# A change to a kernel

A Trainium2 kernel in Tile. Each change is traced through the code before it is run; then its result is given, and at the end why.

## The inputs

From the reference program:

~~~python
D_MODEL = 1024
BATCH = 1
SEQ = 2048
DEPTH = 1
D_MIX = 2 * D_MODEL
D_ATT = D_MIX // 2
ATT_HEAD_DIM = 64
ATT_HEADS = D_ATT // ATT_HEAD_DIM
ATT_STEPS = 128
DILATIONS = (1, 4, 16)
D_SSM = D_MIX - D_ATT
SSM_HEAD_DIM = 64
SSM_HEADS = D_SSM // SSM_HEAD_DIM
SSM_GROUPS = 2
SSM_STATE = 128
CONV_WIDTH = 4
CHUNK = 128
D_CONV = D_SSM + 2 * SSM_GROUPS * SSM_STATE
D_IN_PROJ = 4 * D_ATT + D_SSM + D_CONV + SSM_HEADS
SPLITS = (D_ATT, 2 * D_ATT, 3 * D_ATT, 4 * D_ATT, 4 * D_ATT + D_SSM, 4 * D_ATT + D_SSM + D_CONV)
NORM_EPS = 1e-5
kernel_name = 'hybrid_dilated_attn_ssd_block'
_drawn_inputs = setup_inputs
def setup_inputs(seed: int = 0) -> dict:
    key = jax.random.key(seed)
    ks = jax.random.split(key, 14)
    beta = (8.0 * DEPTH) ** -0.25
    f32 = jnp.float32
    x = jax.random.normal(ks[0], (BATCH, SEQ, D_MODEL), f32)
    col_scale = np.ones((D_IN_PROJ,), np.float32)
    col_scale[2 * D_ATT:3 * D_ATT] = beta
    col_scale[4 * D_ATT + D_SSM:4 * D_ATT + 2 * D_SSM] = beta
    w_in = jax.random.normal(ks[1], (DEPTH, D_MODEL, D_IN_PROJ), f32) * (D_MODEL ** -0.5) * jnp.asarray(col_scale)
    conv_w = jax.random.normal(ks[2], (DEPTH, CONV_WIDTH, D_CONV), f32) * (CONV_WIDTH ** -0.5)
    conv_b = 0.02 * jax.random.normal(ks[3], (DEPTH, D_CONV), f32)
    dt0 = jnp.exp(jax.random.uniform(ks[4], (DEPTH, SSM_HEADS), f32, math.log(1e-3), math.log(1e-1)))
    dt_bias = dt0 + jnp.log(-jnp.expm1(-dt0))
    a_log = jnp.log(jax.random.uniform(ks[5], (DEPTH, SSM_HEADS), f32, 1.0, 16.0))
    d_skip = 1.0 + 0.1 * jax.random.normal(ks[6], (DEPTH, SSM_HEADS), f32)
    att_norm_g = 1.0 + 0.1 * jax.random.normal(ks[7], (DEPTH, D_ATT), f32)
    ssm_norm_g = 1.0 + 0.1 * jax.random.normal(ks[8], (DEPTH, D_SSM), f32)
    w_out = jax.random.normal(ks[9], (DEPTH, D_MIX, D_MODEL), f32) * (D_MIX ** -0.5) * beta
    ln_g = 1.0 + 0.1 * jax.random.normal(ks[10], (DEPTH, D_MODEL), f32)
    ln_b = 0.02 * jax.random.normal(ks[11], (DEPTH, D_MODEL), f32)
    return {'x': x, 'w_in': w_in, 'conv_w': conv_w, 'conv_b': conv_b, 'dt_bias': dt_bias,
            'a_log': a_log, 'd_skip': d_skip, 'att_norm_g': att_norm_g, 'ssm_norm_g': ssm_norm_g,
            'w_out': w_out, 'ln_g': ln_g, 'ln_b': ln_b}
def setup_inputs(seed=0):
    import zlib
    import numpy as np
    out = dict(_drawn_inputs(seed))
    spreads = {}
    factors = {'conv_b': 3.806, 'ln_b': 2.849, 'd_skip': 2.683}
    for name, (base, spread) in spreads.items():
        noise = np.random.default_rng([zlib.crc32(name.encode()), seed]).standard_normal(out[name].shape)
        drawn = base * np.exp(spread * noise) if base else spread * noise
        out[name] = __import__('jax').numpy.asarray(drawn.astype(out[name].dtype))
    for name, factor in factors.items():
        out[name] = (out[name] * factor).astype(out[name].dtype)
    return out
~~~

## The kernel

This version passes the check below. Parts that the changes do not touch are left out, as marked.

~~~python
from contextlib import ExitStack
import numpy as np
import concourse.bass as bass
import concourse.tile as tile
from concourse import mybir
from concourse._compat import with_exitstack
F32 = mybir.dt.float32
F32R = mybir.dt.float32r
AF = mybir.ActivationFunctionType
OP = mybir.AluOpType
PSUM = bass.MemoryType.PSUM
DRAM = bass.MemoryType.DRAM
S = 2048
D = 1024
NR = 16
NJ = 128
# ... lines 17 to 22 left out
def hybrid_layer(ctx, tc, xb, xc, w52, wv, wdt, convw, convb, dtb, alog, dskp, gcol, wout,
                 lng, lnb, tabs, cst, out):
    nc = tc.nc
    def dap(t, off, ap):
        return bass.AP(tensor=t.tensor, offset=t.offset + off, ap=ap)
# ... lines 28 to 34 left out
    d_za = [dtile(f"d_za{i}", [128, S]) for i in range(8)]
    d_v = [dtile(f"d_v{d}", [16, 128, D]) for d in range(2)]
# ... lines 37 to 47 left out
    d_st = [dtile(f"d_st{i}", [3, 4, S]) for i in range(8)]
    d_wd = [dtile(f"d_wd{i}", [3, 2, S]) for i in range(8)]
    ident = consts.tile([128, 128], F32, name="ident")
    one = consts.tile([128, 1], F32, name="one")
# ... lines 52 to 56 left out
    with ExitStack() as c1:
# ... lines 58 to 61 left out
        def home(nm, x, dt=F32R):
            return tp.tile([128, 4, 512], dt, name=f"T{nm}{x}")
        wp = c1.enter_context(tc.tile_pool(name="wp", bufs=1, reuse_waits="tile"))
        ev = c1.enter_context(tc.tile_pool(name="ev", bufs=6, reuse_waits="tile"))
        late = c1.enter_context(tc.tile_pool(name="late", bufs=1))
        sd, H = None, None
        later, count = {}, [0]
        def after(n, f):
            later.setdefault(count[0] + n, []).append(f)
# ... lines 71 to 86 left out
            def load(self, nm, queue, ks=(0, 1, 2, 3), n=4):
                src = xb[self.p, self.BLOCK[nm]]
                few = nm == "R12" and not self.wide
                if few:
                    n = 1
                    if ks[0] == 0:
                        self.tiles()
                elif ks[0] == 0:
                    self.r[nm] = home(*self.place[nm], F32)
                for k in ks[::n]:
                    t = self.r["X"][k] if few else self.r[nm][:, k:k + n].rearrange("p k t -> p (k t)")
                    queue.dma_start(t, src[:, 512 * k:512 * (k + n)])
            def at(self, nm, s):
                return self.r["X"][s.start] if nm == "X" else self.r[nm][:, s]
# ... lines 101 to 126 left out
            def step(self, n, ks=(0, 1, 2, 3)):
                f, *a = self.steps[n]
                place = a.pop() if isinstance(a[-1], tuple) else None
                if place:
                    getattr(self, f)(*a, ks, place)
                else:
                    getattr(self, f)(*a, ks)
        def column_load(q, ct0, ct1, queue, part=False):
            def load(nm, ct, h):
                q[nm] = wp.tile([128, 4, 128], F32, name="wr", bufs=7)
                queue.dma_start(q[nm], w52[ct][:, 4 * h:4 * h + 4, :])
            def first():
                if not part:
                    q["S1"] = wp.tile([128, 4, 128], F32, name="wr", bufs=7)
# ... lines 141 to 143 left out
        def wide_load(q, s, pool):
            def load(nm, queue, ks=(0, 1, 2, 3)):
                ci, kh = int(nm[1]) - 1, int(nm[2]) - 1
                if ks[0] == 0:
                    q[nm] = pool.tile([128, 4, 256], F32, name=nm) if nm != "A12" else wp.tile([128, 4, 256], F32, name="w4")
                a, b = ks[0], ks[-1] + 1
                queue.dma_start(q[nm][:, a:b].rearrange("p k c -> p (k c)"), wv[s, ci, kh][:, 256 * a:256 * b])
            q["S1"] = pool.tile([128, 4, 256], F32, name="S1")
            return load
        class Slots:
            def __init__(self, wide):
                self.wide, self.t, self.two = wide, {}, {}
            def __getitem__(self, i):
                if i not in self.t:
# ... lines 158 to 161 left out
                    else:
                        j, x = (i // 2, i % 2) if i < 4 else (2, i - 5)
                        if j not in self.two:
                            self.two[j] = wp.tile([128, 2, 2, 4, 128], F32R, name="w", bufs=3)
# ... lines 166 to 168 left out
        def column_side(W, q, save, low=nc.gpsimd):
            tt = lambda o, a, b, op=OP.subtract: nc.vector.tensor_tensor(q[o], q[a], q[b], op=op)
            def two(i, nm, ks=(0, 1, 2, 3)):
                s = slice(ks[0], ks[-1] + 1)
                h, l, r = W[i][:, 0, s], W[i][:, 1, s], q[nm][:, s]
                nc.scalar.copy(h, r)
                low.tensor_tensor(l, r, h.bitcast(F32), op=OP.subtract)
                if ks[-1] == 3:
                    save(i, W[i])
            def sums():
                tt("S1", "A21", "A22", OP.add)
                tt("A21", "A11", "A21")
            def third():
                tt("A12", "A12", "A11")
                two(3, "A11")
            return two, [lambda: two(0, "A11"), sums, lambda: two(1, "S1"), lambda: two(2, "A12"),
                         lambda: tt("A11", "S1", "A11"), third,
                         lambda: two(4, "A12"), lambda: two(5, "A22"), lambda: two(6, "A21")]
        def column_reload(W, u, q):
            def step(i):
                t = W[i]
                if i in SUMS:
                    nc.gpsimd.dma_start(t.rearrange("p a k c -> p (a k c)"), d_wc[u, i])
                else:
                    nm = {0: "A11", 2: "A12", 5: "A22"}[i]
                    nc.scalar.copy(t[:, 0], q[nm])
                    nc.gpsimd.tensor_tensor(t[:, 1], q[nm], t[:, 0].bitcast(F32), op=OP.subtract)
            return [lambda i=i: step(i) for i in range(7)]
        def wide_reload(W, s):
            def step(i):
                nc.gpsimd.dma_start(W[i].rearrange("p a k c -> p (a k c)"), d_wv[s, i])
# ... lines 200 to 204 left out
        def products(W, fin, to=None):
            def mm(ps, i, start=True):
                w, (th, tl) = W[i], T[LEFT[i]]
                for k in range(4):
                    nc.tensor.matmul(ps, w[:, 0, k], th[:, k], start=start and k == 0, stop=False,
                                     skip_group_check=not start)
                    nc.tensor.matmul(ps, w[:, 0, k], tl[:, k], start=False, stop=False,
                                     skip_group_check=not start)
                    nc.tensor.matmul(ps, w[:, 1, k], th[:, k], start=False, stop=(k == 3),
                                     skip_group_check=not start)
# ... lines 215 to 244 left out
        def wide_products(W, fin, ramp=False, more=lambda nm: None):
            def mm(ps, i, start=True):
                w, (th, tl) = W[i], T[LEFT[i]]
                order = [(r, k) for r in range(4) for k in range(4)]
                if ramp and i < 4:
                    order.sort(key=lambda x: x[1])
                for r, k in order:
                    o, t = ps[r // 2][:, 256 * (r % 2):256 * (r % 2) + 256], slice(r * NJ, r * NJ + NJ)
                    for j in range(3):
                        nc.tensor.matmul(o, (th, tl)[j == 1][:, k, t], w[:, int(j == 2), k],
                                         start=start and r % 2 == k == j == 0, stop=(k == 3 and j == 2),
                                         skip_group_check=True)
                return ps
# ... lines 258 to 264 left out
            def first():
# ... lines 266 to 294 left out
            def f(ci, q, b, e):
                for x in range(2):
                    nc.sync.dma_start(dap(d_v[0], 4 * (8 * p + 4 * q + 2 * b + x) * D + 512 * s + 256 * ci,
                                          [[64 * D, 32], [D, 4], [1, 256]]), e[:, 256 * x:256 * x + 256])
            return f
        def steps_of(p, pool, wd):
# ... lines 301 to 313 left out
            def turn():
# ... lines 315 to 319 left out
                add = lambda o, a, b: nc.vector.tensor_tensor(o, a, b, op=OP.add)
# ... lines 321 to 330 left out
        def wout_load(pool, j):
# ... lines 332 to 334 left out
            after(3, lambda: split_w(e, hf, raw, pool.tile([128, 2, 512], F32R, name="wot", bufs=4)))
        def fin_z(p, i):
            def f(ci, q, e):
                nc.scalar.activation(e, e, AF.Silu)
                s = 512 * (2 * p + q)
                nc.sync.dma_start(d_za[i + ci][:, s:s + 512], e)
            return f
        def fin_qk(p, i, to):
            def f(ci, q, e):
                s = 512 * (2 * p + q)
                nc.sync.dma_start(to[i + ci][:, s:s + 512], e)
# ... lines 346 to 348 left out
            def f(ci, q, e):
                nc.scalar.activation(t[:, :, ci, 4 * q:4 * q + 4].rearrange("p n r j -> p r n j"),
                                     e.rearrange("p (r n j) -> p r n j", r=4, j=8), AF.Silu)
                if (ci, q) == (1, 0):
                    nc.sync.dma_start(dap(d_zs[i // 4], 256 * p + i % 4 * 64,
                                          [[512, 128], [128 * 512, 16], [1, 128]]),
                                      t.rearrange("p n c r j -> p n (c r j)"))
            return f
        def fin_u(i):
            def f(ci, q, e):
                nc.sync.dma_start(d_cu[i + ci][:, q], e)
# ... lines 360 to 368 left out
            def f(ci, q, e):
                nc.vector.tensor_copy(U[ci][:, 1 + q, 1:NJ], U[ci][:, 17 + q, 0:NJ - 1])
                if (ci, q) in ((1, 0), (0, 1)):
                    for n, g in conv_steps(U[ci], i + ci):
                        after(n + (3 if i == 10 else 5) * ci, g)
            return f
        def conv_steps(U, i):
            acc, out = {}, []
            def first(c):
                acc[c] = ss.tile([128, 512], F32, name="ss")
                nc.scalar.activation(acc[c], U[:, 4 * c:4 * c + 4, :].rearrange("p s j -> p (s j)"), AF.Copy,
                                     scale=cw[:, i, 0:1])
# ... lines 381 to 383 left out
            def last(c):
                if c == 0:
                    out.append(cp.tile([128, 16, NR, 8], F32, name="co", bufs=1))
# ... lines 387 to 407 left out
        def decays(dp):
# ... lines 409 to 452 left out
            cs = late.tile([128, 16, 16], F32, name="wdr")
# ... lines 454 to 483 left out
        def ssd1(A):
# ... lines 485 to 499 left out
            for h in range(8):
                nc.scalar.activation(mt[:, h, :], csb[:, h, :], AF.Relu, scale=-1.0,
                                     bias=cs[:, n, 8 * g + h:8 * g + h + 1])
# ... lines 503 to 568 left out
        layout = [Slots(x[0] == "v") for _, x in jobs]
        units = [(n, g) for n in range(16) for g in range(2)]
        spots = [7 * 26 + 2 + 4 * i if i < 13 else 7 * 36 + 4 * (i - 13) for i in range(32)]
        SSD, U2, Un, Q = {}, None, None, {}
        def ssd_plan():
# ... lines 574 to 577 left out
            def load(i):
                SSD[i] = ssd_load(*units[i])
# ... lines 580 to 585 left out
        def keep_wide(s):
            return lambda i, t: nc.sync.dma_start(d_wv[s, i], t.rearrange("p a k c -> p (a k c)").bitcast(F32))
        def keep_sums(u):
            def f(i, t):
                if u is not None and i in SUMS:
                    nc.sync.dma_start(d_wc[u, i], t.rearrange("p a k c -> p (a k c)").bitcast(F32))
# ... lines 592 to 608 left out
        def prepare(m):
            ph, (kind, i) = jobs[m + 1]
            wide_now = jobs[m][1][0] == "v"
            W, q = layout[m + 1], Q.setdefault(m + 1, {})
            if kind == "v":
                if ph == 1 and i == 1:
                    two, fs = column_side(W, q, keep_wide(1))
                    times = (4, 4, 5, 6, 6, 7, 8, 9, 10)
                else:
                    fs, times = wide_reload(W, i), (2, 4, 6, 7, 8, 9, 10)
            elif ph == 2:
                fs = column_reload(W, rest.index((kind, i)), q)
                times = (4, 4, 5, 5, 6, 6, 7) if wide_now else (1, 2, 3, 4, 5, 7, 8)
            else:
                u = rest.index((kind, i)) if ph == 1 and (kind, i) in rest else None
                two, fs = column_side(W, q, keep_sums(u), nc.gpsimd if m else nc.vector)
                times = (4, 5, 5, 6, 6, 7, 7, 8, 9) if wide_now else (1, 2 + (m == 1), 3 + (m == 1), 3, 4, 5, 6, 7, 8)
            for t, f in zip(times, fs):
                after(t, f)
        MORE = {0: {n: (n,) for n in ("B11", "T1", "B21", "B22")}, 11: {n: (n,) for n in ("B11", "T1", "B21", "B22")}}
        E = mybir.EngineType
        cps, sub = ExitStack(), ExitStack()
        cp = cps.enter_context(tc.tile_pool(name="cpa", bufs=1, side="right", reuse_waits="tile"))
        with tc.manual_schedule(engines={E.PE, E.DVE, E.Activation, E.Pool}):
            tok = Tokens(0, ("T3", "h"))
# ... lines 634 to 645 stand in the diff
            tok.step("B11", (0,))
# ... lines 647 to 666 stand in the diff
            nc.sync.dma_start(cw, convw)
            cb = late.tile([128, 12], F32, name="cb")
            nc.sync.dma_start(cb, convb)
            dsk = late.tile([128, 8], F32, name="dsk")
            nc.sync.dma_start(dsk, dskp)
            dts = late.tile([128, 16, 16], F32, name="dts")
# ... lines 673 to 685 stand in the diff
                later.setdefault(254 + 5 * j, []).append(lambda j=j: copy_v(1, j))
            for j in range(32):
                later.setdefault(8 + 27 * j // 16, []).append(lambda j=j: wout_load(wo, j))
            for m, (ph, (kind, i)) in enumerate(jobs):
                p = ph % 2
                if m + 1 < len(jobs):
                    prepare(m)
                    if jobs[m + 1][0] != ph:
                        tok = Tokens(jobs[m + 1][0] % 2)
                        for t, nm in ((0, "R12"), (1, "R11"), (3, "R22"), (5, "R21")):
                            after(t, lambda nm=nm, k=tok: k.load(nm, nc.gpsimd))
                        for t, n in ((3, "B11"), (4, "T1r"), (5, "T1"), (6, "T2r"), (6, "T3r"), (7, "B21"), (7, "B22"),
                                     (8, "T2"), (9, "T4r"), (9, "T4"), (10, "T3")):
                            after(t, lambda n=n, k=tok: k.step(n))
                ask(m, 1, nc.scalar)
                ask(m, 2, nc.scalar)
                if kind == "v":
                    if m == 11:
                        dt = steps_of(1, vr, wdr)
                        after(5, dt[1])
                        dps = decays(vr)
                        after(6, lambda: next(dps, None))
# ... lines 708 to 739 left out
                if m == 10:
                    sub.close()
                    cps.close()
                    vr = sub.enter_context(tc.tile_pool(name="vr2", bufs=1, side="right", reuse_waits="tile"))
                if m == 12:
                    sub.close()
                    cp = cps.enter_context(tc.tile_pool(name="cpb", bufs=1, side="right", reuse_waits="tile"))
            while any(later.values()):
                flush()
    with ExitStack() as c2:
        qk = [c2.enter_context(tc.tile_pool(name=f"qk{i}", bufs=1, side="right", reuse_waits="tile")) for i in range(2)]
        stp = c2.enter_context(tc.tile_pool(name="stp", bufs=2, side="right", reuse_waits="tile"))
        cm_ = c2.enter_context(tc.tile_pool(name="cm", bufs=1, side="right", reuse_waits="tile"))
        psN = c2.enter_context(tc.tile_pool(name="psN", bufs=1, space=PSUM, reuse_waits="tile"))
        io = c2.enter_context(tc.tile_pool(name="io", bufs=1, reuse_waits="tile"))
        psS = c2.enter_context(tc.tile_pool(name="psS", bufs=4, space=PSUM, reuse_waits="tile"))
        psT = c2.enter_context(tc.tile_pool(name="psT", bufs=2, space=PSUM, reuse_waits="tile"))
        f2 = lambda a: a.rearrange("p r j -> p (r j)")
        f4 = lambda a: a.rearrange("p a b j -> p (a b j)")
        def load_pair(pr):
            A = {"pr": pr, "num": [], "tab": {}, "v": {}, "vs": {}}
            A["st"] = stp.tile([128, 192], F32, name="st")
            return A
        def load_x(A, x):
            t = qk[A["pr"] % 2].tile([128, NR, NJ], F32, name=x)
            nc.gpsimd.dma_start(f2(t), (d_q if x == "q" else d_k)[A["pr"]])
            A[x] = {0: t} if x == "q" else t
        def load_tab(A, d, queue=nc.sync):
            pr = A["pr"]
# ... lines 769 to 782 stand in the diff
            if d == 0:
                c = kh * 16 + blk
            elif d == 1:
                c = 64 + blk // 4 * 16 + kh * 4 + blk % 4
            else:
                c = 128 + kh * 16 + blk
            return A["st"][:, c:c + 1]
        def first(d, qd, b):
            return d == 0 or qd == 0 and (d == 1 or b == 0)
        def permute(A, d):
            src, t = A["q"][0], io.tile([128, 16, 128], F32, name="ex", bufs=3)
# ... lines 794 to 804 left out
        def cols(d, qd, half, i):
            w = 128 if first(d, qd, 2 * i + half) else 192
            return slice(384 - w, 384) if i else slice(0, w)
        def keys(A, d, qd, bq, h, a):
            k, f = A["k"][64 * h:64 * h + 64], first(d, qd, bq)
            if d == 0:
                return k[:, 4 * qd + bq, :]
            w = 16 if d == 1 else 4
            j = 2 * w * (qd if d == 1 else 4 * qd + bq)
            lo, hi = (j, j + 2 * w) if f else (j + w * (a - 2), j + w * (a + 1))
            k = k[:, 4 * bq:4 * bq + 4, lo:hi] if d == 1 else k[:, :, lo:hi]
            return k.rearrange("p r (c j) -> p c r j", j=4)
        def scores(A, d, qd, half):
            P = io.tile([128, 2, 512], F32, name="P", bufs=3)
            tab = A["tab"][d]
            sp = [psS.tile([128, 512], F32, name="S") for h in range(2)]
            for i in range(2):
                blk, cs = 4 * qd + 2 * i + half, cols(d, qd, half, i)
                for h in range(2):
                    for a in range(2):
                        o, kv = sp[h][64 * a:64 * a + 64, cs], keys(A, d, qd, 2 * i + half, h, a)
                        if d:
                            o = o.rearrange("p (c r j) -> p c r j", r=kv.shape[2], j=4)
                        nc.tensor.matmul(o, A["q"][d][64 * h:64 * h + 64, blk, 64 * a:64 * a + 64], kv,
                                         start=True, stop=True)
            for h in range(2):
                for i in range(2):
                    blk, cs = 4 * qd + 2 * i + half, cols(d, qd, half, i)
                    t = tab[:, h, 0:128] if cs.stop - cs.start == 128 else tab[:, h, 128:320]
                    nc.vector.tensor_tensor_reduce(P[:, h, cs], sp[h][:, cs], t, -0.125, 3.0e38, OP.add, OP.min,
                                                   accum_out=stat(A, 0, d, h, blk))
            for h in range(2):
                for i in range(2):
                    blk, cs = 4 * qd + 2 * i + half, cols(d, qd, half, i)
                    p = P[:, h, cs]
                    nc.scalar.activation(p, p, AF.Exp, bias=stat(A, 0, d, h, blk), scale=-1.0,
                                         accum_out=stat(A, 1, d, h, blk))
            return P
        def warm(A):
            ps = psT.tile([128, 512], F32, name="T")
            x = A["k"]
            for n in range(2):
                nc.tensor.matmul(ps, x[:, 0, :], x[:, 4:8, :].rearrange("p r j -> p (r j)"), start=True, stop=True)
        def transposes(d, qd, half, P):
            tp = psT.tile([128, 2, 2, 128], F32, name="T")
            for h in range(2):
                for i in range(2):
                    nc.tensor.transpose(tp[:, h, i], P[:, h, 256 * i:256 * i + 128], ident)
            pt = io.tile([128, 2, 2, 128], F32, name="PT", bufs=4)
            nc.vector.tensor_copy(pt, tp)
            new = [i for i in range(2) if not first(d, qd, 2 * i + half)]
            if not new:
                return pt, None
            tc_ = psT.tile([128, 2, 2, 128], F32, name="T")
            for h in range(2):
                nc.tensor.transpose(tc_[:, 0, h], P[:, h, 128:256], ident)
            pc = io.tile([128, 2, 128], F32, name="PC", bufs=2)
            rows = slice(64 * new[0], 128)
            nc.vector.tensor_copy(pc[rows], tc_[rows, 0])
            return pt, pc
        def values(A, d, qd, half, pts):
            pt, pc = pts
# ... lines 867 to 888 stand in the diff
                    if first(d, qd, 2 * i + half):
                        continue
                    for h in range(2):
                        w = v[rows, m - i] if a == i else vs[rows, m - 2 * i]
# ... lines 893 to 910 stand in the diff
            ps = psT.tile([128, 512], F32, name="T")
            nc.tensor.transpose(ps[0:w, 0:128], st[:, 128 * part:128 * part + w], ident)
            t = cm_.tile([128, 128], F32, name="sT", bufs=1)
            rows, j = ((slice(64, 128), 16), (slice(0, 64), 4))[part]
            if part == 0:
                nc.scalar.copy(t[0:64], ps[0:64, 0:128])
            nc.scalar.copy(t[rows].rearrange("p (r a j) -> p a r j", a=2, j=j),
                           ps[rows, 0:128].rearrange("p (a r j) -> p a r j", a=2, j=j))
            if part == 0:
                nc.sync.dma_start(dap(dst, 0, [[128, 64], [1, 128]]), t[0:64])
                for n in range(4):
                    nc.sync.dma_start(dap(dst, 4 * S + 32 * n, [[512, 16], [128, 4], [1, 32]]),
                                      t[64 + 16 * n:80 + 16 * n].rearrange("b (s j) -> b s j", j=32))
            else:
                for kh in range(4):
                    nc.sync.dma_start(dap(dst, (8 + kh) * S, [[8, 16], [128, 16], [1, 8]]),
# ... lines 927 to 933 stand in the diff
                mm = A["mm"] = cm_.tile([128, 32], F32, name="mm")
                nc.vector.tensor_tensor(mm, m_[:, 0], m_[:, 1], op=OP.min)
                nc.vector.tensor_tensor(mm, mm, m_[:, 2], op=OP.min)
                nc.vector.tensor_tensor(m_, mm[:, None, :].to_broadcast([128, 3, 32]), m_, op=OP.subtract)
            mm = A["mm"]
            if part == 1:
                nc.scalar.activation(m_, m_, AF.Exp)
                nc.vector.tensor_tensor(s_, s_, m_, op=OP.mult)
                nc.vector.tensor_tensor(mm, s_[:, 0], s_[:, 1], op=OP.add)
                nc.vector.tensor_tensor(mm, mm, s_[:, 2], op=OP.add)
            if part == 2:
                nc.vector.reciprocal(mm, mm)
                nc.vector.tensor_tensor(m_, m_, mm[:, None, :].to_broadcast([128, 3, 32]), op=OP.mult)
                nc.sync.dma_start(dap(d_wd[A["pr"]], 0, [[32, 128], [2 * S, 3], [1, 32]]), m_)
        def broadcast(A, d):
            wb = A["w", d] = cm_.tile([128, NR, NJ], F32, name="wb", bufs=3)
            if d and A["pr"] < 7:
                nc.vector.memset(wb[:, 0, 0:1], 0.0)
            for h in range(2):
                nc.sync.dma_start(f2(wb[64 * h:64 * h + 64]), dap(d_wd[A["pr"]], (d * 2 + h) * S, [[0, 64], [1, S]]))
        def load_z(A):
            A["zt"] = cm_.tile([128, NR, NJ], F32, name="wb", bufs=3)
            nc.sync.dma_start(f2(A["zt"]), d_za[A["pr"]])
        def keep_u(A, queue):
            queue.dma_start(dap(d_ua, A["pr"] * 128, [[7 * 128, 128], [128 * 7 * 128, 16], [1, 128]]),
                            A["u"].rearrange("p (n t) -> p n t", t=128))
        def combine(A, k):
            pr = A["pr"]
            last = pr == 7
            eng = nc.vector if last else nc.gpsimd
            pv = lambda a: a.rearrange("p r (n j) -> p r n j", j=8)
            pu = lambda a: a.rearrange("p (n r j) -> p r n j", r=NR, j=8)
            if k in (0, 1, 3):
                d = k - k // 2
                if last:
                    broadcast(A, d)
                wb = A["wb"] = A.pop(("w", d))
                eng.tensor_tensor(wb, A["num"][d], wb, op=OP.mult)
# ... lines 972 to 976 left out
            elif last:
                for i in range(4):
                    u7.append(io.tile([128, 2, 2, 128], F32, name="PT", bufs=4).rearrange("p a b t -> p (a b) t"))
# ... lines 980 to 988 left out
        W, SP, u7, free, os_ = {}, {}, [], [], []
        def big(name, dt=F32R):
            pool, n = ring[name]
            return f2(pool.tile([128, NR, NJ], dt, name=name.split("_")[0], bufs=n))
# ... lines 993 to 997 left out
        def row():
            return f2(io.tile([128, 2, 512], F32, name="P", bufs=3))
        def part(t, a):
            return t[:, a * D:a * D + D].rearrange("p (c t) -> p c t", t=128)
        def fetch_raw(n, br, u=None):
            u = raw[n, br] = (row() if u is None else u).rearrange("p (c t) -> p c t", t=128)
            queue = nc.gpsimd if (n, br) in ((0, 0), (1, 0)) else nc.sync
            if br:
                for g in range(2):
                    queue.dma_start(u[:, 4 * g:4 * g + 4], d_us[g][n])
            else:
                queue.dma_start(u[:, 0:7], d_ua[n])
        def split(n, br, cs=slice(0, 8), parts=(0, 1)):
            if (n, br) not in SP:
                SP[n, br] = free.pop(0)
            u, t = raw[n, br], SP[n, br]
            if not br and cs.stop == 8:
                nc.vector.tensor_copy(u[:, 7, :], u7[n // 4][:, n % 4])
            if 0 in parts:
                nc.scalar.copy(part(t, 0)[:, cs], u[:, cs])
            if 1 in parts:
                (nc.gpsimd if (n, br) == (0, 1) else nc.vector).tensor_tensor(
                    part(t, 1)[:, cs], u[:, cs], part(t, 0)[:, cs].bitcast(F32), op=OP.subtract)
        def squares(n, br):
            u = raw.pop((n, br))
            nc.scalar.activation(u, u, AF.Square)
            tbs.append(tbs.pop(0))
            sr[n, br] = f2(io.tile([128, 2, 128], F32, name=tbs[0], bufs=1))[:, 0:128]
# ... lines 1026 to 1032 stand in the diff
        banks = [("S", psS), ("S", psS), ("S", psS), ("S", psS), ("T", psT), ("T", psT)]
        pns = ["N0", "N1"]
        def product(n, br, hf):
            t = SP[n, br]
            uh, ul = part(t, 0), part(t, 1)
            s = slice(hf * 512, hf * 512 + 512)
            name, pool = banks[0]
            banks.append(banks.pop(0))
# ... lines 1041 to 1046 left out
            if hf:
                free.append(SP.pop((n, br)))
                return ps
            pns.append(pns.pop(0))
            pn = psN.tile([128, 512], F32, name=pns[0])
            nc.tensor.matmul(pn[:, 0:1], sr.pop((n, br)), one, start=True, stop=True)
            r = small[:, 8 * n + br:8 * n + br + 1]
            nc.scalar.activation(r, pn[:, 0:1], AF.Sqrt, bias=epst, scale=1.0 / D)
            nc.vector.reciprocal(r, r)
            return ps
        def add(n, br, hf, ps):
            r, o = small[:, 8 * n + br:8 * n + br + 1], O[n][:, hf * 512:hf * 512 + 512]
            nc.vector.scalar_tensor_tensor(o, ps, r, o, op0=OP.mult, op1=OP.add)
        def norm(n):
# ... lines 1061 to 1067 left out
            nc.scalar.activation(sd_, mv[:, 1:2], AF.Sqrt, bias=epst)
            nc.vector.reciprocal(sd_, sd_)
            rows = out[n * 128:(n + 1) * 128]
            if n == 15:
                for s in (slice(0, 512), slice(512, D)):
                    nc.vector.scalar_tensor_tensor(o[:, s], o[:, s], mv[:, 0:1], lg[:, s], op0=OP.subtract,
                                                   op1=OP.mult)
                    nc.vector.scalar_tensor_tensor(o[:, s], o[:, s], sd_, lb[:, s], op0=OP.mult, op1=OP.add)
                    nc.sync.dma_start(rows[:, s], o[:, s])
                return
            nc.vector.tensor_scalar(o, o, mv[:, 0:1], sd_, op0=OP.subtract, op1=OP.mult)
            nc.gpsimd.tensor_tensor(o, o, lg, op=OP.mult)
            nc.gpsimd.tensor_tensor(o, o, lb, op=OP.add)
# ... lines 1081 to 1092 stand in the diff
        E = mybir.EngineType
        with tc.manual_schedule(engines={E.PE, E.DVE, E.Activation, E.Pool, E.SP}):
            for i in range(len(todo) + TA + 1):
                if i < len(todo):
                    pr, d, qd, half = todo[i]
                    if i == 0:
                        pairs[0] = load_pair(0)
                        load_tab(pairs[0], 0, nc.gpsimd)
                        load_x(pairs[0], "q")
                        load_x(pairs[0], "k")
                        for k in range(3):
                            if k:
                                load_tab(pairs[0], k, nc.gpsimd)
                            load_v(pairs[0], "v", k)
                            if k:
                                load_v(pairs[0], "vs", k)
                        permute(pairs[0], 1)
                    if (d, qd, half) == (0, 0, 0):
                        permute(pairs[pr], 2)
                    pts[i] = scores(pairs[pr], d, qd, half)
                    if i < 4:
                        warm(pairs[0])
                if 0 <= i - TA < len(todo):
                    pr, d, qd, half = todo[i - TA]
                    pts[i - TA] = transposes(d, qd, half, pts[i - TA])
                if i > TA:
                    pr, d, qd, half = todo[i - TA - 1]
                    values(pairs[pr], d, qd, half, pts.pop(i - TA - 1))
                    if (d, qd, half) == (1, 3, 1):
                        statistics(pairs[pr], 0)
                    if (d, qd, half) == (2, 3, 1):
                        if pr < 7:
                            load_tab(pairs[pr + 1], 1)
                        statistics(pairs[pr], 1)
                        gather(pairs[pr])
# ... lines 1128 to 1149 stand in the diff
                        load_z(pairs[pr - 1])
                    if pr == 7 and at in ((2, 0, 1), (2, 1, 0)):
                        split(0, 1, slice(4 * qd, 4 * qd + 4), (0,))
                    if pr == 7 and at == (2, 1, 0):
                        split(0, 1, parts=(1,))
                    if at in STEPS:
                        k, x, nx, *dd = STEPS[at]
                        if pr and k is not None:
                            combine(pairs[pr - 1], k)
                        if x and pr + nx < 8 and (pr or nx):
                            if dd:
                                load_v(pairs[pr + nx], x, dd[0])
                            else:
                                load_x(pairs[pr + nx], x)
                    if at == (2, 2, 0) and pr < 7:
                        permute(pairs[pr + 1], 1)
                    if pr < 7:
                        continue
                    for e, hf, name in LOADS.get(at, ()):
# ... lines 1169 to 1179 stand in the diff
            os_.append(X)
            free.append(big("ex"))
            fetch_raw(2, 1)
            squares(0, 1)
# ... lines 1184 to 1193 left out
            for i, (k, hf) in enumerate(items):
                n, br = ops[k]
                ps = product(n, br, hf)
                adds.append((n, br, hf, ps))
                if i == 2:
                    for j in range(2):
                        scaled(j)
                    add(*adds.pop(0))
                    add(*adds.pop(0))
                    for j in range(3):
                        combine(A, j)
                    load_w(0, 0, "num")
                    fetch_raw(3, 1)
                    residual(2)
                    residual(3)
                if i > 4:
                    while adds:
                        add(*adds.pop(0))
                if br == 0 and hf:
                    norm(n)
                if i in splits:
                    j = splits[i]
                    split(*ops[j])
# ... lines 1217 to 1223 stand in the diff
                        residual(ops[j + 1][0])
                        scaled(ops[j + 1][0])
                if i == 3:
                    fetch_raw(0, 0)
                    for j in range(2, 4):
                        scaled(j)
                    for j in range(3, 6):
                        combine(A, j)
                        if j < 5:
                            add(*adds.pop(0))
                if i == 4:
                    for e, name in enumerate(("num", "vs", "v", "wb", "num", "wb", "num")):
# ... lines 1236 to 1240 left out
                    lgb = big("wb", F32)
                    lg, lb = lgb[:, 0:D], lgb[:, D:2 * D]
                    nc.sync.dma_start(lg, dap(lng, 0, [[0, 128], [1, D]]))
                    nc.sync.dma_start(lb, dap(lnb, 0, [[0, 128], [1, D]]))
# ... lines 1245 to 1261 left out
    for lo, dil, within, kw in ((128, 4, 4 * (p % 16) + p % 64 // 16, 16 * (p % 64 // 16) + 4 * (p % 4) + p % 16 // 4),
                                (448, 1, 16 * (p % 4) + np.array(RR)[p % 64 // 4],
                                 16 * (p % 4) + np.array(RR)[p % 64 // 4])):
# ... lines 1265 to 1277 left out
    A = {}
# ... lines 1279 to 1298 left out
def kernel(**inputs):
# ... lines 1300 to 1303 left out
    args = [nc.dram_tensor(n, a.shape, mybir.dt.from_np(a.dtype), kind="ExternalInput").ap()
            for n, a in arrays.items()]
    args.append(nc.dram_tensor("out_0_dram", (S, D), F32, kind="ExternalOutput").ap())
# ... lines 1307 to 1311 left out
~~~

## The check

Each version is built for the chip and then run in the instruction-level simulator with its race detector on. The run must end, and the outputs must be finite and agree with the reference within bounds. A version can fail by a data race, a semaphore race, a deadlock, NaN or inf, wrong values, a read of memory that it has not written, or a refusal by the build. The simulator fills memory that was never written with NaN and refuses most reads of bytes that still belong to an earlier tile. Tile gives a tile its slot at its first write; tiles of one tag take their slots in the order in which the code first writes them, while other ready work may be reordered; a deadlock over slots is found when the kernel is built.

## Change 1, to the kernel above

~~~diff
--- before.py
+++ after.py
@@ -634,12 +634,15 @@
             Q[0] = {}
             vr = sub.enter_context(tc.tile_pool(name="vr", bufs=1, side="right", reuse_waits="tile"))
             load = wide_load(Q[0], 0, vr)
-            two, wsteps = column_side(layout[0], Q[0], keep_wide(0), nc.vector)
+            two, _ = column_side(layout[0], Q[0], keep_wide(0), nc.vector)
+            diff = lambda o, a, b, op=OP.subtract: nc.vector.tensor_tensor(Q[0][o], Q[0][a], Q[0][b], op=op)
             load("A11", nc.sync, (0, 1))
             tok.load("R11", nc.sync, (0,), 1)
             tok.load("R11", nc.sync, (1,), 1)
             load("A11", nc.sync, (2, 3))
             tok.load("R11", nc.sync, (2, 3), 2)
+            wdraw = vr.tile([128, 8, 16], F32, name="wd")
+            nc.sync.dma_start(wdraw, wdt)
             two(0, "A11", (0, 1))
             load("A12", nc.scalar)
             tok.load("R21", nc.sync)
@@ -647,20 +650,19 @@
             load("A21", nc.scalar)
             tok.step("B11", (1,))
             load("A22", nc.scalar)
-            wdraw = vr.tile([128, 8, 16], F32, name="wd")
-            nc.sync.dma_start(wdraw, wdt)
             wdr = late.tile([128, 8, 32], F32R, name="wdr")
             dt = steps_of(0, vr, wdr)
             tok.load("R12", nc.sync)
-            tok.load("R22", nc.sync)
             two(0, "A11", (2, 3))
-            tok.step("B11", (2, 3))
+            tok.step("B11", (2,))
+            tok.step("B11", (3,))
+            nc.scalar.copy(wdr[:, :, 0:16], wdraw)
+            nc.vector.tensor_tensor(wdr[:, :, 16:32], wdraw, wdr[:, :, 0:16].bitcast(F32), op=OP.subtract)
             two(2, "A12")
             tok.step("B21")
-            nc.scalar.copy(wdr[:, :, 0:16], wdraw)
-            nc.vector.tensor_tensor(wdr[:, :, 16:32], wdraw, wdr[:, :, 0:16].bitcast(F32), op=OP.subtract)
             nc.sync.dma_start(ident, cst[:, 0:128])
             nc.sync.dma_start(gc, gcol)
+            tok.load("R22", nc.sync)
             tri = late.tile([128, 128], F32, name="tri")
             nc.sync.dma_start(tri, cst[:, 128:256])
             cw = late.tile([128, 12, 4], F32, name="cw")
@@ -673,13 +675,12 @@
             cs = None
             een = late.tile([128, 15, 16], F32, name="een")
             dec = late.tile([128, 15, 16], F32, name="dec")
-            wsteps[1]()
-            wsteps[2]()
-            tok.step("T1r")
-            tok.step("T1")
-            for t, fs in enumerate(((4, 5, "T2r"), ("T2",), ("B22", 6, "T3r"), ("T4r", "T4", 7), ("T3", 8))):
-                for f in fs:
-                    after(t, wsteps[f] if isinstance(f, int) else lambda f=f: tok.step(f))
+            first = [("S1", "A21", "A22", OP.add), ("T1r", (0, 1)), (1, "S1"), ("T1r", (2, 3)), ("T1",),
+                     ("S1", "S1", "A11"), ("T2r", (0, 1)), (3, "S1"), ("T2r", (2, 3))]
+            for t, fs in enumerate((first, [("T2",)], [("B22",), ("A12", "A12", "S1"), ("T3r",), (4, "A12")],
+                                    [("T4r",), ("T4",), (5, "A22")], [("T3",), ("A21", "A11", "A21"), (6, "A21")])):
+                for n, *a in fs:
+                    after(t, lambda f=two if isinstance(n, int) else diff if n in Q[0] else tok.step, a=a, n=n: f(n, *a))
             after(6, dt[1])
             for j in range(16):
                 later.setdefault(95 + 4 * j, []).append(lambda j=j: copy_v(0, j))
@@ -769,14 +770,14 @@
             tb = A["tab"][d] = io.tile([128, 2, (128, 320, 320)[d]], F32, name=f"tb{d}", bufs=1)
             c0 = (0, 128, 448)[d]
             queue.dma_start(tb, tabs[2 * pr:2 * pr + 2, :, c0:c0 + tb.shape[2]].rearrange("h p c -> p h c"))
-        def load_v(A, x, d):
+        def load_v(A, x, d, queue=nc.gpsimd):
             o, t, c0 = int(x == "vs"), io.tile([128, 16, 128], F32, name=x, bufs=3), A["pr"] * 128
             A[x][d] = t
             if d == 0:
                 for j in range(4):
                     nc.gpsimd.dma_start(t[j:128:4], dap(d_v[0], j * D + c0, [[64 * D, 32], [4 * D, 16], [1, 128]]))
             else:
-                nc.gpsimd.dma_start(t[:, 0:16 - o], dap(d_v[d % 2], 64 * o * D + c0,
+                queue.dma_start(t[:, 0:16 - o], dap(d_v[d % 2], 64 * o * D + c0,
                                                         [[D, 128], [128 * D, 16 - o], [1, 128]]))
         def stat(A, k, d, h, blk):
             kh = 2 * k + h
@@ -867,22 +868,22 @@
             if half == 0:
                 if qd == 0:
                     A["num"].append(cm_.tile([128, NR, NJ], F32, name="num", bufs=6))
-                A["N"] = [psN.tile([128, 512], F32, name=f"N{i}") for i in range(2)]
-            num, v, vs = A["num"][d], A["v"][d], A["vs"].get(d)
+                A["N"] = psN.tile([128, 512], F32, name=f"N{qd % 2}")
+            N, num, v, vs = A["N"], A["num"][d], A["v"][d], A["vs"].get(d)
             at = lambda bq: 4 * bq + qd if d == 1 else 4 * qd + bq
-            out = lambda i, h, lo, hi: A["N"][i][64 * h:64 * h + 64, 128 * half + lo:128 * half + hi]
+            out = lambda i, h, lo, hi: N[64 * h:64 * h + 64, 256 * i + 128 * half + lo:256 * i + 128 * half + hi]
             def mm(o, l, r, start):
                 nc.tensor.matmul(o, l, r, start=start, stop=True, skip_group_check=True)
             for i in range(2):
-                m = at(2 * i + half)
+                m, new = at(2 * i + half), half == i == 0
                 if first(d, qd, 2 * i + half):
                     for h in range(2):
-                        mm(out(i, h, 0, 128), v[:, m, 64 * h:64 * h + 64], pt[:, h, i], half == 0)
+                        mm(out(i, h, 0, 128), v[:, m, 64 * h:64 * h + 64], pt[:, h, i], new)
                     continue
                 for a in range(2):
                     for h in range(2):
                         w = (v, vs)[a != i][:, m - (a == i == 0 or a != i), 64 * h:64 * h + 64]
-                        mm(out(i, h, 64 * a, 64 * a + 64), w, pt[:, h, i, 64 * a:64 * a + 64], half == 0 and a == 0)
+                        mm(out(i, h, 64 * a, 64 * a + 64), w, pt[:, h, i, 64 * a:64 * a + 64], new and a == 0)
             for a in range(2):
                 for i in range(2):
                     m, rows = at(2 * i + half), slice(64 * i, 64 * i + 64)
@@ -893,18 +894,14 @@
                         mm(out(i, h, 64 * a, 64 * a + 64), w[:, 64 * h:64 * h + 64],
                            pc[rows, h, 64 * a:64 * a + 64], False)
             if half == 1:
-                for i in range(2):
-                    nm = A["N"][i][:, 0:256]
-                    if d == 0:
-                        copy = nc.vector.tensor_copy if i else nc.scalar.copy
-                        copy(f2(num[:, 4 * qd + 2 * i:4 * qd + 2 * i + 2, :]), nm)
-                    elif d == 1:
-                        o = num.rearrange("p (b s) (n a j) -> p n b a s j", b=4, a=2, j=16)[:, qd, 2 * i:2 * i + 2]
-                        nc.scalar.copy(o, nm.rearrange("p (b a s j) -> p b a s j", b=2, a=2, s=4))
-                    else:
-                        j = 8 * (4 * qd + 2 * i)
-                        nc.scalar.copy(num[:, :, j:j + 16].rearrange("p r (n j) -> p n r j", j=4),
-                                       nm.rearrange("p (n r j) -> p n r j", r=16, j=4))
+                if d == 0:
+                    (nc.vector.tensor_copy if qd % 2 else nc.scalar.copy)(f2(num[:, 4 * qd:4 * qd + 4, :]), N)
+                elif d == 1:
+                    o = num.rearrange("p (b s) (n a j) -> p n b a s j", b=4, a=2, j=16)[:, qd]
+                    nc.scalar.copy(o, N.rearrange("p (b a s j) -> p b a s j", b=4, a=2, s=4))
+                else:
+                    nc.scalar.copy(num[:, :, 32 * qd:32 * qd + 32].rearrange("p r (n j) -> p n r j", j=4),
+                                   N.rearrange("p (n r j) -> p n r j", r=16, j=4))
         def statistics(A, part):
             pr, st, dst = A["pr"], A["st"], d_st[A["pr"]]
             w = (128, 64)[part]
@@ -927,7 +924,7 @@
                                       t[16 * kh:16 * kh + 16].rearrange("b (r j) -> b r j", j=8))
         def gather(A):
             cm = A["cm"] = cm_.tile([128, 3, 2, 32], F32, name="cm")
-            nc.gpsimd.dma_start(cm, dap(d_st[A["pr"]], 0, [[32, 128], [2 * S, 6], [1, 32]]))
+            (nc.gpsimd if A["pr"] == 7 else nc.sync).dma_start(cm, dap(d_st[A["pr"]], 0, [[32, 128], [2 * S, 6], [1, 32]]))
         def weights(A, part):
             m_, s_ = A["cm"][:, :, 0], A["cm"][:, :, 1]
             if part == 0:
@@ -1026,7 +1023,7 @@
             nc.vector.tensor_reduce(sr[n, br], u.rearrange("p c t -> p t c"), axis=mybir.AxisListType.X, op=OP.add)
         def residual(n):
             o = O[n] = os_[n // 2][:, n % 2 * D:n % 2 * D + D] if n < 4 else O.pop(n - 4)
-            (nc.scalar if 1 < n < 4 else nc.sync).dma_start(o, xc[n * 128:(n + 1) * 128, :])
+            (nc.scalar if n < 4 else nc.sync).dma_start(o, xc[n * 128:(n + 1) * 128, :])
         def scaled(n):
             nc.scalar.activation(O[n], O[n], AF.Copy, scale=ALPHA)
         raw, sr, tbs = {}, {}, ["tb1", "tb2"]
@@ -1081,12 +1078,12 @@
             nc.sync.dma_start(rows, o)
         O = {}
         pairs = {}
-        STEPS = {(0, 0, 0): (None, "v", 0, 2), (0, 0, 1): (None, "vs", 0, 2), (1, 0, 0): (0, "q", 1),
+        STEPS = {(1, 0, 0): (0, "q", 1),
                  (1, 1, 0): (1, "k", 1), (1, 2, 0): (2, "v", 1, 0), (1, 3, 0): (3, None, 0), (2, 0, 0): (None, "v", 1, 1),
                  (2, 1, 0): (4, "vs", 1, 1), (2, 2, 0): (5, None, 0)}
-        LOADS = {(1, 0, 0): ((8, None, "k_0"),), (1, 1, 0): ((9, None, "q_0"),), (1, 2, 0): ((10, None, "ex"),),
-                 (1, 3, 0): ((11, None, "vs"),), (2, 0, 0): ((12, 0, "q_1"), (13, 0, "v")), (2, 1, 0): ((14, 0, "v"),),
-                 (2, 1, 1): ((15, 0, "vs"),)}
+        LOADS = {(1, 0, 0): ((8, None, "k_0"),), (1, 1, 0): ((9, None, "q_0"),), (1, 2, 0): ((11, None, "vs"),),
+                 (1, 3, 0): ((12, 0, "q_1"), (13, 0, "v")), (2, 1, 0): ((10, None, "ex"),),
+                 (2, 2, 0): ((14, 0, "v"), (15, 0, "vs"))}
         todo = [(pr, d, qd, half) for pr in range(8) for d in range(3) for qd in range(4) for half in range(2)]
         pts = {}
         TA = 2
@@ -1128,22 +1125,20 @@
                         if pr == 7:
                             for e in range(12, 16):
                                 load_w(e, 1)
-                            os_.append(big("k_1", F32))
-                            for n in range(2):
-                                residual(n)
-                            keep_u(pairs[6], nc.sync)
                     at = d, qd, half
-                    if pr and at in ((0, 2, 1), (0, 3, 0), (0, 3, 1)):
-                        weights(pairs[pr - 1], 2 * qd + half - 5)
                     if at == (0, 0, 0) and pr < 7:
                         pairs[pr + 1] = load_pair(pr + 1)
                     if at == (0, 0, 0) and pr:
-                        if pr > 1:
-                            keep_u(pairs[pr - 2], nc.sync)
-                    if pr and at == (0, 3, 0):
+                        load_v(pairs[pr], "v", 2, nc.sync)
+                        load_v(pairs[pr], "vs", 2, nc.sync)
+                    if pr and at == (0, 2, 0):
                         load_tab(pairs[pr], 2)
-                    if pr and at in ((0, 3, 1), (1, 1, 0), (1, 2, 1)):
-                        broadcast(pairs[pr - 1], d + (at == (1, 2, 1)))
+                    if pr > 1 and at == (1, 0, 0):
+                        keep_u(pairs[pr - 2], nc.sync)
+                    if pr and at in ((0, 2, 0), (0, 2, 1), (0, 3, 0)):
+                        weights(pairs[pr - 1], 2 * qd + half - 4)
+                    if pr and at in ((0, 3, 0), (1, 0, 1), (1, 2, 0)):
+                        broadcast(pairs[pr - 1], d + (at == (1, 2, 0)))
                     if pr < 7 and at == (1, 1, 1):
                         load_tab(pairs[pr + 1], 0)
                     if pr and at == (2, 0, 0):
@@ -1169,11 +1164,11 @@
                         load_w(e, hf, name)
                     if at == (2, 0, 0):
                         zt7 = cm_.tile([128, NR, NJ], F32, name="num", bufs=6)
-                        nc.gpsimd.dma_start(f2(zt7), d_za[7])
+                        free += [big("num"), big("num")]
+                    if at == (1, 2, 0):
                         X = big("ex", F32)
                         for j in range(2):
                             fetch_raw(j, 1, X[:, j * D:j * D + D])
-                        free += [big("num"), big("num")]
         with tc.manual_schedule(engines={E.PE, E.DVE, E.Activation, E.Pool}):
             A = pairs[7]
             small = stp.tile([128, 192], F32, name="st")
@@ -1217,7 +1212,13 @@
                     if i == 0:
                         for n in range(3):
                             weights(A, n)
+                        os_.insert(0, big("k_1", F32))
+                        for n in range(2):
+                            residual(n)
                     squares(*ops[j])
+                    if i == 0:
+                        keep_u(pairs[6], nc.scalar)
+                        nc.scalar.dma_start(f2(zt7), d_za[7])
                     for m in (j + 2,) if 4 < j < 30 else ():
                         fetch_raw(*ops[m])
                     if j >= 7 and j + 1 < 32 and ops[j + 1][1]:
~~~

### Trace

**1. Hunks in order.**
- a. Prologue: `wsteps` is dropped and `diff` added. The `wdraw` load and the `wdr` split move earlier, the R22 load later, and B11 is stepped as (2,), (3,).
- b. Job 0 column steps are rewritten with `two`, `diff` and `tok.step`. T1r and T2r run in halves, all through `after`.
- c. `load_v` gains `queue`.
- d. `values`: one PSUM tile `N{qd%2}` of 512 columns replaces two tiles. Start flags and evacuation copies change.
- e. `gather` moves to sync for pr<7.
- f. `residual` n=0,1 moves to scalar.
- g. STEPS loses the d=2 v/vs loads. LOADS is retimed (tags ex, vs, v, q_1).
- h. The `k_1` tile, residuals and `keep_u(6)` leave the loop. The v/vs d=2 loads move to sync, and `load_tab`, `keep_u`, `weights`, `broadcast` are retimed.
- i. The `zt7` DMA leaves the loop, and `X` moves to (1,2,0).
- j. Tail: `os_.insert(0, k_1)`, residuals, `keep_u(6)`, `zt7` DMA.

**2. Hunk b algebra.** Old operands: W1 = S1 = A21+A22; A11' = S1−A11 gives W3; A12−A11' gives W4; W5 = A22; W6 = A11−A21 with the original A11.
New operands: W1 from S1, then S1 −= A11 gives W3, A12 −= S1 gives W4 (after `two(2,"A12")` has read A12), and W5 = A22. A11 is never overwritten, so W6 = A11−A21. All seven match.
Dispatch by `n in Q[0]`: the keys are S1, A11, A12, A21, A22, and no token step name collides. `n` and `a` are bound as defaults.

**3. Timing of `first`.** S1, W1, T1r and T1 were immediate and now run at flush time 0, where W3 already stood. Is product 1 emitted before that flush? W1 takes its `w` slot at that point. The body of `wide_products` and `flush` is left out. The printed `column_side` times put W1 at 3 and later for other jobs, which are prepared one job ahead, so they do not decide this. T1r over (0,1) and (2,3) covers all four k through `step(n, ks)`. R22 is still loaded before T2r and B22.

**4. Hunk a.** `wdraw` is written by its DMA before the copy reads it, and `wdr` is declared before the copy. `steps_of(0, vr, wdr)` keeps its place relative to `wdr`.

**5. Hunk d, start flags.** Columns are 256i+128·half+[0,128): (0,0)→0–128, half 1 of i=0→128–256, i=1→256–384 and 384–512. The Trainium skill, "PSUM — Partial Sum Buffer", states that a start clears the written-bits of the whole bank on the quadrants written, and that later matmuls overwrite where the bit is clear.
At half=0, i=0, h=0 starts partitions 0–63 and h=1 starts 64–127, whether through the `first` branch or through a=0. All other first writes use start=False on clear bits and overwrite. The `pc` matmuls then add onto set bits. No start follows a partial sum, so values hold.

**6. Hunk d, copies.** Block index bq = 2i+half equals column/128. For d=0, `num[:,4qd:4qd+4]` takes 512 columns in order. For d=1, b=4 matches the old b slice. For d=2, the old j = 32qd+16i with width 16 becomes 32qd with width 32, and n runs 0..7 on both sides: 8·16·4 = 512. Each bank has one reader.

**7. Hunk d, row tiles in one bank.** The second loop reads `rows = slice(64*i, 64*i+64)` of both `w` and `pc`. So i=0 uses PE row tile 0–63 and i=1 uses row tile 64–127, each with K=64.
Run d=1, qd=1, half=0, where neither block is `first`:
- a=0, i=0, h=0: rows 0–63 → N1, partitions 0–63, columns 0–64.
- a=0, i=0, h=1: rows 0–63 → partitions 64–127.
- a=0, i=1, h=0: rows 64–127 → N1, partitions 0–63, columns 256–320.
- a=0, i=1, h=1: rows 64–127 → partitions 64–127.
- a=1 repeats the alternation.

Before the change `A["N"][i]` gave each row tile its own bank. Now both row tiles write the same bank and the same quadrants, two instructions apart on TensorE. The PSUM page states that different row tiles may not access one bank at the same time, that software must synchronise them, and that disjoint columns still collide. The Trainium skill, "TensorE: Matmul & The Clock Gate", states that matmuls on different row tiles run concurrently, starting about 4 ns apart, so in-order completion does not separate them.
The column ranges are disjoint, and `mm` adds no wait. Two TensorE instructions get queue order only. This is an unordered bank conflict.
First occurrence: d=0 is always `first`, and d=1 with qd=0 is too. Pair 0 at (1,1,0) therefore meets it, on every schedule.

**8. Hunks c, g, h, v slots.** Tags v and vs keep bufs=3. The d=2 load of pair pr at (0,0,0) reuses the slot of pair pr−1's d=2 tile, whose last `values` was emitted one step earlier. Allocation order is unchanged, and the DMA is fp32 to fp32, legal on sync. Sync may stall on that release, but the readers do not depend on later sync work.

**9. Weights and broadcast.** Parts 0, 1, 2 fall at (0,2,0), (0,2,1), (0,3,0). `broadcast` d=0 follows part 2 within (0,3,0). d=1 is at (1,0,1) and d=2 at (1,2,0), before combines 1 at (1,1,0) and 3 at (1,3,0). With `wb` bufs=3, d=0, 1, 2 fill three slots, and `zt` at (2,0,0) reuses d=0's slot as before. `gather` on sync reads `d_st` under tracked dependencies.

**10. keep_u and ex.** `keep_u(pr−2)` at (1,0,0) precedes `combine(pr−1,0)` in the same step. The tag of `A["u"]` is in lines left out.
For ex with pr=7, the allocations are q1 and q2 permutes, then `X` at (1,2,0) and weight 10 at (2,1,0). `X` takes the slot of pair 6's q2, which is free. Weight 10 takes pair 7's q1 slot, whose scores are finished by then. `X` is filled before `split(0,1)` at (2,0,1).

**11. Tail.** `os_.insert(0, …)` keeps k_1 at index 0 and `X` at index 1. `scaled(0,1)` at i=2 follows the residuals at i=0. `zt7` is now first written after the two free `num` tiles may be, which shifts slots within six. Its consumers come at i=3. The `num` rotation with `load_w` is partly left out, so a slot deadlock cannot be excluded here.

**12. Weighing.** Values and flags check out. The deferred W1 and the `zt7` slot order are only possible faults resting on unseen lines. The row-tile conflict in the shared N bank is certain from pair 0 at (1,1,0). The forecast is a PSUM bank conflict, reported as a data race.

Verdict before the run: it fails with a data race (chance of passing: 22 in 100).

### Result

The version failed with a data race.

~~~text
PsumBankConflict: PSUM bank conflict (core 0): PE WRITE(N1_11488) and the earlier PE WRITE(N1_11488) both use PSUM bank 1, partitions 0-31, and nothing orders them: the earlier instruction is PE instruction #5995 and engine PE is only synchronized with PE instructions through #5968. PSUM collision: two Tensor Engine matmuls from different row tiles (stationary operands at SBUF partitions 0 and 64, tiling mode 64x64) write the same PSUM bank quadrant (partitions 0-63 and 0-63) without ordering. The PE array runs different row tiles of one tiling mode concurrently; on trn2 this is NRT error 1004 (PSUM_COLLISION) at 4 or more fp32 columns per matmul and silently wrong sums at 1-2 columns.
Prior Instruction I-11497 :  PE Matmult out=[dt.float32@N1_11488_set:[[512, 64], [1, 64]]] in=[dt.float32@PC_11450_set:[[256, 64], [1, 64]], dt.float32@v_11037_set+128:[[2048, 64], [1, 64]]] start_tensor_calc=False stop_tensor_calc=True tile_size=(64, 64) tile_position=(0, 0) 
Current Instruction I-11499 :  PE Matmult out=[dt.float32@N1_11488_set+256:[[512, 64], [1, 64]]] in=[dt.float32@PC_11450_set+16384:[[256, 64], [1, 64]], dt.float32@vs_11039_set+131968:[[2048, 64], [1, 64]]] start_tensor_calc=False stop_tensor_calc=True tile_size=(64, 64) tile_position=(64, 0) 
~~~

## Trying a fix

Step 7 found it: I-11497 reads `PC` and `v` at row tile 0, and I-11499 reads `PC` and `vs` at row tile 64. Both write bank 1, partitions 0-63, of `N1_11488`. The repair tried here keeps the one `N` bank and lets each quadrant receive 64-row matmuls from only one row tile.

~~~diff
--- before.py
+++ after.py
@@ -859,8 +859,8 @@
             tc_ = psT.tile([128, 2, 2, 128], F32, name="T")
             for h in range(2):
-                nc.tensor.transpose(tc_[:, 0, h], P[:, h, 128:256], ident)
+                for i in new:
+                    nc.tensor.transpose(tc_[64 * h:64 * h + 64, 0, i], P[:, h, 128 + 64 * i:192 + 64 * i], ident)
             pc = io.tile([128, 2, 128], F32, name="PC", bufs=2)
-            rows = slice(64 * new[0], 128)
-            nc.vector.tensor_copy(pc[rows], tc_[rows, 0])
+            nc.vector.tensor_copy(pc[:, new[0]:2], tc_[:, 0, new[0]:2])
             return pt, pc
         def values(A, d, qd, half, pts):
@@ -887,11 +887,12 @@
             for a in range(2):
                 for i in range(2):
-                    m, rows = at(2 * i + half), slice(64 * i, 64 * i + 64)
+                    m = at(2 * i + half)
                     if first(d, qd, 2 * i + half):
                         continue
                     for h in range(2):
-                        w = v[rows, m - i] if a == i else vs[rows, m - 2 * i]
+                        rows = slice(64 * h, 64 * h + 64)
+                        w = v[rows, m - i] if a == h else vs[rows, m - i - h]
                         mm(out(i, h, 64 * a, 64 * a + 64), w[:, 64 * h:64 * h + 64],
-                           pc[rows, h, 64 * a:64 * a + 64], False)
+                           pc[rows, i, 64 * a:64 * a + 64], False)
             if half == 1:
                 if d == 0:
~~~

Head h now reads rows 64h to 64h+63 and writes those same partitions, so the two row tiles never share a quadrant. `vs[p, n]` equals sequence row 64 + 128n + p, so the new `w` picks the same value rows. `PC` keeps its size. Risks are a check that forbids row tiles per whole bank, where the message names quadrants, and the deferred `first` steps or `zt7` order, which the first fault may have hidden. Chance of passing: 72 in 100.

The patched version was refused by the build.

~~~text
DOES NOT COMPILE: (Matmult: I-11450)Source Kernel "kernel:"File "kernel.py",line 862 [INTERNAL_ERROR] [NCC_IBIR151] PSUM partition on transpose matrix multiplication outputs must be 0, got partition 64 instead!
[cut]
~~~

### A second try, on top of the first

The first try's patch fell short. Its cause was not disproved, since the build stopped before the race detector could run, and the refusal comes from a line that the patch brought in. The message names a `Matmult` on kernel line 862 and says that a transpose output must start at partition 0 but got 64; the message is cut after that. The patched `nc.tensor.transpose(tc_[64 * h:64 * h + 64, 0, i], ...)` starts at 64 · 1 = 64 for `h` = 1. The printed transposes into `tp` and `ps[0:w, 0:128]` start at 0. The repair can place the keys of head 1 in partitions 64-127 without transpose mode. A plain matmul with `P` as the stationary operand and `ident` as the moving one gives the same transposed block. The printed matmuls of `scores` and `values` already write outputs that start at partition 64.

~~~diff
--- before.py
+++ after.py
@@ -860,5 +860,6 @@
             for h in range(2):
                 for i in new:
-                    nc.tensor.transpose(tc_[64 * h:64 * h + 64, 0, i], P[:, h, 128 + 64 * i:192 + 64 * i], ident)
+                    nc.tensor.matmul(tc_[64 * h:64 * h + 64, 0, i], P[:, h, 128 + 64 * i:192 + 64 * i], ident,
+                                     start=True, stop=True)
             pc = io.tile([128, 2, 128], F32, name="PC", bufs=2)
             nc.vector.tensor_copy(pc[:, new[0]:2], tc_[:, 0, new[0]:2])
~~~

The product is P.T @ `ident`, with 128 contraction rows and 64 output partitions, a shape that `values` already uses at partition 64. Each output is started and stopped once, and a later start in the bank clears only bits, so the first data stay. Every factor is 1 or 0 against finite exponentials, so the values should hold. The remaining risks are the detector's view of row tiles in separate quadrants and a fault elsewhere in the change that has not yet shown. Chance of passing: 73 in 100.

The patched version passed the check.

The run confirms that splitting the row tiles by head cures the conflict. The 512-column `N` tile and its merged copies stay, and no ordering is added; the patched version was not run on a chip. It gives up the transpose mode of `PC`, using up to four identity matmuls for two transposes. In the first forecast, "equals sequence row" should read row of `d_v[d % 2]`. No other printed place needs the mend. The change's other hunks were not tested alone.

## Why change 1 failed

The deciding rule comes from the message and from the Trainium skill, "PSUM — Partial Sum Buffer": matmuls from different row tiles of one tiling mode must not write one bank and quadrant without ordering, which queue order does not give. Before the change, `A["N"][i]` gave each row tile its own tile, and two live tiles never share a bank.

A chip would be harmed by the failing version: its matmuls write 64 fp32 columns, and that page gives error 1004 at four or more.

The trace in hindsight. Step 7 decided it and holds. Step 8 is false for `vs`: that tag takes two tiles per pair (d=1 and d=2) over three slots, so in rotation its d=2 load follows pair pr−1's d=1 tile, not its d=2 tile. The claim holds for `v`, and the slip does not bear on the fault.

Steps 3, 10 and 11 left doubts that rested on left-out lines: the deferred W1, the tag of `A["u"]` and the `zt7` slot order. The patched version keeps those parts of the change and passes, so none of them fails the check. It also keeps the start flags of step 5 and the merged copies of step 6, and their values agree with the reference. The change's `N` layout was sound; what it lacked was an assignment of row tiles that keeps them in separate quadrants.

To carry over. When a change merges PSUM tiles into one bank, list the operand start partitions and row counts of every matmul that writes it. Matmuls from different row tiles of one tiling mode into the same bank and quadrant can collide even on disjoint columns unless something beyond queue order separates them.
